# A change to a kernel

A Trainium2 kernel in raw Bass for eight cores. Each change is traced through the code before it is run; then its result is given, and at the end why.

## The inputs

From the reference program:

~~~python
D_MODEL = 2048
BATCH = 16
SEQ = 2048
DEPTH = 2
WIDTH_POOL = D_MODEL // 4
WIDTH_CONV = (3 * D_MODEL) // 8
WIDTH_SGU = D_MODEL - WIDTH_POOL - WIDTH_CONV
POOL_WINDOWS = (2, 4, 8, 16)
N_POOL_GROUPS = len(POOL_WINDOWS)
POOL_GROUP_DIM = WIDTH_POOL // N_POOL_GROUPS
CONV_WIDTH = 31
N_SGU_HEADS = 6
SGU_HEAD_DIM = WIDTH_SGU // N_SGU_HEADS
CHUNK = 128
D_FF = 4 * D_MODEL
IN_WIDTH = WIDTH_POOL + 2 * WIDTH_CONV + 2 * WIDTH_SGU
N_MOD = 6
LN_EPS = 1e-5
ALPHA = (2.0 * DEPTH) ** 0.25
BETA = (8.0 * DEPTH) ** -0.25
MOD_INIT = 0.5
kernel_name = 'hybrid_pool_conv_sgu_deepnorm_block'
def setup_inputs(seed: int = 0) -> dict:
    key = jax.random.key(seed)
    ks = jax.random.split(key, 24)
    f32 = jnp.float32
    nrm = lambda k, shape, s: jax.random.normal(k, shape, f32) * s
    L, D = DEPTH, D_MODEL
    return {
        'x': nrm(ks[0], (BATCH, SEQ, D), 1.0),
        'c': nrm(ks[1], (BATCH, D), 1.0),
        'w_mod': nrm(ks[2], (L, D, N_MOD * D), MOD_INIT * D ** -0.5),
        'b_mod': nrm(ks[3], (L, N_MOD * D), 0.02),
        'w_in': nrm(ks[4], (L, D, IN_WIDTH), D ** -0.5),
        'w_pool': nrm(ks[5], (L, N_POOL_GROUPS, POOL_GROUP_DIM, POOL_GROUP_DIM), POOL_GROUP_DIM ** -0.5),
        'ls_pool': 1.0 + nrm(ks[6], (L, WIDTH_POOL), 0.02),
        'conv_w': nrm(ks[7], (L, CONV_WIDTH, WIDTH_CONV), CONV_WIDTH ** -0.5),
        'conv_b': nrm(ks[8], (L, WIDTH_CONV), 0.02),
        'ln_conv_g': 1.0 + nrm(ks[9], (L, WIDTH_CONV), 0.02),
        'ln_conv_b': nrm(ks[10], (L, WIDTH_CONV), 0.02),
        'w_sgu': nrm(ks[11], (L, N_SGU_HEADS, CHUNK, CHUNK), CHUNK ** -0.5),
        'b_sgu': 1.0 + nrm(ks[12], (L, N_SGU_HEADS, CHUNK), 0.02),
        'ln_sgu_g': 1.0 + nrm(ks[13], (L, WIDTH_SGU), 0.02),
        'ln_sgu_b': nrm(ks[14], (L, WIDTH_SGU), 0.02),
        'w_out': nrm(ks[15], (L, D, D), BETA * D ** -0.5),
        'ln_mix_g': 1.0 + nrm(ks[16], (L, D), 0.02),
        'ln_mix_b': nrm(ks[17], (L, D), 0.02),
        'w_ff1': nrm(ks[18], (L, D, D_FF), D ** -0.5),
        'w_ff2': nrm(ks[19], (L, D_FF, D), BETA * D_FF ** -0.5),
        'ln_ff_g': 1.0 + nrm(ks[20], (L, D), 0.02),
        'ln_ff_b': nrm(ks[21], (L, D), 0.02),
    }
~~~

## The kernel

This version passes the check below. Parts that the changes do not touch are left out, as marked.

~~~python
import numpy as np
import concourse.bass as bass
import concourse.mybir as mybir
from concourse.bass_utils import run_bass_kernel_spmd
from contextlib import ExitStack
F32 = mybir.dt.float32
BF16 = mybir.dt.bfloat16
U8 = mybir.dt.uint8
I32 = mybir.dt.int32
F32R = mybir.dt.float32r
AF = mybir.ActivationFunctionType
ALU = mybir.AluOpType
D = 2048
KC = 16
T = 512
L_ALL = 2
# ... lines 17 to 21 left out
NCV = 12
# ... lines 23 to 28 left out
NGC = 192
NMU = NGC // 2
U_A, U_GV, U_ZU, U_OUT, U_F1, U_F2 = 0, 2, 8, 11, 19, 51
NU = 83
# ... lines 33 to 61 left out
class K:
    def __init__(self, nc, es):
        self.nc, self.es = nc, es
        self.dry = False
        self.eng = {}
        for name, h in (("pe", nc.tensor), ("act", nc.scalar), ("dve", nc.vector),
                        ("pool", nc.gpsimd), ("sp", nc.sync)):
            self.eng[name] = Eng(h, self.newsem("e_" + name), is_pe=(name == "pe"))
    def newsem(self, name):
        return Sem(self.es.enter_context(self.nc.semaphore(name)))
    def _waits(self, E, reads, writes):
        deps = {}
        def add(tk):
# ... lines 75 to 87 left out
        for s, v in deps.items():
            if s is E.sem and E.is_pe:
# ... lines 90 to 94 left out
    def op(self, eng, fn, reads=(), writes=(), inc=True):
# ... lines 96 to 104 left out
        for R in reads:
            if R.r.get(E.sem, 0) < v:
# ... lines 107 to 111 left out
    def dma(self, q, out, in_, reads, writes, sem, **kw):
# ... lines 113 to 128 left out
class Buf:
    def __init__(self, arena_ap, lo, nbytes, name):
        self.a, self.lo, self.nbytes, self.name = arena_ap, lo, nbytes, name
        self.reg = Region("sb", lo, lo + nbytes, name)
        self._subs = {}
    def v(self, dt, lo=0, n=None):
        esz = 4 if dt in (F32, I32, F32R) else (2 if dt == BF16 else 1)
        if n is None:
            n = (self.nbytes - lo) // esz
        return self.a[:, self.lo + lo:self.lo + lo + n * esz].bitcast(dt)
    def sub(self, lo, nbytes):
        key = (lo, nbytes)
        if key not in self._subs:
            self._subs[key] = Region("sb", self.lo + lo, self.lo + lo + nbytes, f"{self.name}[{lo}]")
        return self._subs[key]
class Bg:
    def __init__(self, items, s0, s1):
        self.items, self.s0, self.s1, self.done = items, s0, s1, 0
    def pump(self, i):
        want = len(self.items) * (i + 1 - self.s0) / float(self.s1 - self.s0)
        while self.done < len(self.items) and self.done < want:
            self.items[self.done]()
            self.done += 1
    def flush(self):
        while self.done < len(self.items):
            self.items[self.done]()
            self.done += 1
def build_program(npair):
# ... lines 157 to 159 left out
        return nc.dram_tensor(name, shape, dt, kind=kind).ap()
    x_d = dram("x", [ntile * 128, KC * T], F32, "ExternalInput")
    y_d = dram("y", [ntile * 128, KC * T], F32, "ExternalOutput")
# ... lines 163 to 173 left out
    xp_d = dram("xp", [ntile * 128, KC * T], F32, "Internal")
# ... lines 175 to 178 left out
    with es:
        k = K(nc, es)
        ARENA = 225088
        arena = es.enter_context(nc.sbuf_tensor("arena", [128, ARENA], U8))[:, :]
# ... lines 183 to 197 left out
        X = [alloc("xA", 32768), alloc("xB", 32768)]
        HT = [alloc("hA", 16384), alloc("hB", 16384)]
# ... lines 200 to 213 left out
        AT = [ualloc("aA", 576 * 4), ualloc("aB", 576 * 4)]
# ... lines 215 to 217 left out
        ACC = [alloc("accA", 2048), alloc("accB", 2048)]
        ACQ = [alloc("acqA", 2048), alloc("acqB", 2048)]
        SQ = [alloc(f"sq{i}", 2048) for i in range(2)]
        FT = [alloc(f"ft{i}", 576 * 4) for i in range(2)]
# ... lines 222 to 227 left out
        DER = alloc("der", 6 * L_ALL * 32 * 4)
# ... lines 229 to 240 left out
        BMD = alloc("bmd", NGC * 4)
# ... lines 242 to 256 left out
        x0sem = [k.newsem(f"x0s{i}") for i in range(8)]
        xsem = [k.newsem(f"xs{i}") for i in range(2)]
        psem = [k.newsem(f"ps{i}") for i in range(8)]
        hwsem = [k.newsem(f"hw{i}") for i in range(2)]
        hrsem = [k.newsem(f"hr{i}") for i in range(12)]
# ... lines 262 to 265 left out
        xT = [b_.v(F32).rearrange("p (k t) -> p k t", t=T) for b_ in X]
        hT = [b_.v(BF16).rearrange("p (k t) -> p k t", t=T) for b_ in HT]
        yT = [b_.v(BF16).rearrange("p (k t) -> p k t", t=T) for b_ in Y]
        h1T = [b_.v(BF16).rearrange("p (k t) -> p k t", t=T) for b_ in H1]
        UV = arena[:, U0:U0 + USIZE].bitcast(BF16)
        hg0 = HG[0].lo - U0
        assert HG[1].lo - HG[0].lo == 48 * HW * 2
        hg = UV[:, hg0 // 2:hg0 // 2 + 2 * 48 * HW].rearrange("p (b g t) -> p b g t", b=2, t=HW)
        vln = [b_.v(BF16).rearrange("p (b f) -> p b f", f=768) for b_ in VLN]
        aT = [b_.v(F32) for b_ in AT]
        ft = [b_.v(F32) for b_ in FT]
        a8s = [v.rearrange("q (p s) -> q p s", s=72) for v in aT]
        f8s = [v.rearrange("q (p s) -> q p s", s=72) for v in ft]
        sq = [b_.v(F32) for b_ in SQ]
        acc, acq = [b_.v(F32) for b_ in ACC], [b_.v(F32) for b_ in ACQ]
# ... lines 281 to 287 left out
        der = DER.v(F32)
        bmd = BMD.v(F32)
        def xr(b, kc):
            return X[b].sub(kc * 2048, 2048)
        def hr(b, kc):
            return HT[b].sub(kc * 1024, 1024)
        def yr(b, kc):
            return Y[b].sub(kc * 1024, 1024)
        def h1r(b, j):
            return H1[b].sub(j * 1024, 1024)
        def hgr(b, c):
            return HG[b].sub(c * 8 * HW * 2, 8 * HW * 2)
        SHM, S1M, GMA, SHF, S1F, GFA = range(6)
# ... lines 301 to 308 stand in the diff
                n = len(dreg)
                dreg[(kind, g)] = Region("dram", n, n + 1, f"{kind}{g}")
            return dreg[(kind, g)]
        order = []
        fetched = {}
        ring = {}
        usz = {"w": UE * 2, "z": ZE * 2, "c": CE * 2, "m": UE * 2, "k": KE * 4}
        def ring_reset():
# ... lines 317 to 327 stand in the diff
            while ring["issued"] < len(order):
                kind, g = order[ring["issued"]]
                n = usz[kind]
                spots = [s_ * SLOT for s_ in range(RING // SLOT) if all(a != s_ * SLOT for _, a in ring["live"])]
                if not spots:
                    return
                lo = min(spots, key=lambda a: ring["last"].get(a, -1))
                ring["last"][lo] = ring["issued"]
                i = ring["issued"]
                key = (lo, n)
# ... lines 338 to 342 left out
                if kind == "m":
                    k.dma("pool", buf.v(BF16), wmod_d[rows, :], [], [buf.reg], ringsw[s], max_dma_last_dim=8192)
                elif kind == "k":
                    k.dma("sp", buf.v(F32), wk_d[rows, :], [], [buf.reg], ringsem[s])
                else:
                    f_d, b_d = {"w": (wsl_d, wb_d), "z": (wz_d, wzb_d), "c": (wcv_d, wcvb_d)}[kind]
                    cnt = fetched.get((kind, g), 0)
                    fetched[(kind, g)] = cnt + 1
                    need = 1 if late_store(kind, g) else 0
                    if cnt <= need:
                        k.dma("pool", buf.v(BF16), f_d[rows, :], [], [buf.reg], ringsw[s], max_dma_last_dim=8192)
                        if cnt == need:
                            ring["st"][i] = (b_d[rows, :], kind, g, s)
                    else:
                        k.dma("sp", buf.v(BF16), b_d[rows, :], [dr(kind, g)], [buf.reg], ringsem[s])
                ring["live"].append((i, lo))
                ring["bufs"][i] = buf
                ring["issued"] += 1
        def w_get(kind, g):
            if k.dry:
                order.append((kind, g))
                return None
            i = ring["taken"]
            assert order[i] == (kind, g), (order[i], kind, g)
            ring_fill()
            assert ring["issued"] > i
            ring["taken"] += 1
            buf = ring["bufs"].pop(i)
            if i in ring["st"]:
                out, kind_, g_, s = ring["st"].pop(i)
                k.dma("sp", out, buf.v(BF16), [buf.reg], [dr(kind_, g_)], stsem[s])
# ... lines 374 to 379 left out
        def precast(kind, g):
            w = w_get(kind, g)
            w_free(w)
        def mm16(wv, e0, wreg, rhs, rregs, bank, bankr, ks=range(KC)):
# ... lines 384 to 389 left out
        def setup():
            for buf, src in ((C2, c2_d), (BMD, bmod_d), (PP, pp_d)):
                k.dma("sp", buf.v(F32), src, [], [buf.reg], csem)
            for b_ in (PP, C2, BMD):
                b_.reg.w = (csem, csem.count)
# ... lines 395 to 407 left out
        def setup2():
            k.op("pool", lambda: nc.gpsimd.iota(IOTA.v(I32, 0, 16), pattern=[[1, 8], [8, 2]], base=1,
                                                channel_multiplier=0), [], [IOTA.reg])
            k.op("dve", lambda: nc.vector.tensor_copy(out=IOTF.v(F32, 0, 16), in_=IOTA.v(I32, 0, 16)),
                 [IOTA.reg], [IOTF.reg])
            for g in range(4):
                k.op("dve", lambda g=g: nc.vector.tensor_scalar(
                    out=invc[:, g * 16:(g + 1) * 16], in0=IOTF.v(F32, 0, 16), scalar1=float(2 << g), scalar2=None,
                    op0=ALU.min), [IOTF.reg, INVC.reg], [INVC.reg])
            k.op("dve", lambda: nc.vector.reciprocal(out=invc, in_=invc), [INVC.reg], [INVC.reg])
        def layer_consts(l):
# ... lines 419 to 428 left out
            k.op("dve", lambda: nc.vector.scalar_tensor_tensor(
                out=wsm.rearrange("p (a t) -> p a t", t=128),
                in0=IOTF.v(F32).unsqueeze(1).to_broadcast([128, 6, 128]), scalar=PP.v(F32)[:, ROWI:ROWI + 1],
                in1=wsm.rearrange("p (a t) -> p a t", t=128), op0=ALU.is_ge, op1=ALU.mult),
# ... lines 433 to 435 left out
            for h0, nh in ((0, 4), (4, 2)):
# ... lines 437 to 440 left out
                for h in range(h0, h0 + nh):
                    k.op("dve", lambda h=h: nc.vector.scalar_tensor_tensor(
                        out=ch[:, h, :], in0=bank[:, (h - h0) * 128:(h - h0 + 1) * 128],
                        scalar=ppv("lnsb", l, h), in1=bsr[:, h * 128:(h + 1) * 128],
                        op0=ALU.mult, op1=ALU.add), [bankr, PP.reg, r], [CH.sub(h * 512, 512)])
            w_free(w)
        def mod_unit(u):
# ... lines 448 to 452 left out
            for c in range(2):
                for kc in range(KC):
                    e0 = (c * 16 + kc) * 128
                    k.op("pe", lambda c=c, kc=kc, e0=e0: nc.tensor.matmul(
                        bank[:, c * 2:c * 2 + 2], lhsT=wv[:, e0:e0 + 128], rhs=c2b[:, kc, :], start=(kc == 0),
                        stop=(kc == KC - 1)), [w[1].reg, C2B.reg], [bankr], inc=(kc == KC - 1))
            w_free(w)
            l, m, kc0 = u // 48, (u % 48) // 8, (u % 8) * 2
            sc = 1.0 / ALPHA if m in (2, 5) else 1.0
            a = ((l * 6 + m) * 16 + kc0) * 2
            k.op("dve", lambda: nc.vector.scalar_tensor_tensor(
# ... lines 464 to 502 stand in the diff
        def ln_stats_items(b, nfeat, ec, fp):
            inv = 1.0 / nfeat
            def sa():
                k.op("pe", lambda: nc.tensor.matmul(banks[SUMB], lhsT=onef, rhs=acc[b], start=True, stop=True),
                     [ONEF.reg, ACC[b].reg], [bank_r[SUMB]])
                k.op("pe", lambda: nc.tensor.matmul(banks[SQB], lhsT=onef, rhs=acq[b], start=True, stop=True),
                     [ONEF.reg, ACQ[b].reg], [bank_r[SQB]])
            def sb():
                k.op("act", lambda: nc.scalar.activation(out=acc[b], in_=banks[SUMB], func=AF.Square, scale=inv),
                     [bank_r[SUMB]], [ACC[b].reg])
            def sc():
                k.op("dve", lambda: nc.vector.scalar_tensor_tensor(
                    out=acc[b], in0=banks[SQB], scalar=inv, in1=acc[b], op0=ALU.mult, op1=ALU.subtract),
# ... lines 516 to 522 left out
        def main_ln_items(b, l, gname, bname, after):
            items = [nop] + ln_stats_items(b, float(D), 1, True)
            def norm(kc):
                k.op("dve", lambda: nc.vector.scalar_tensor_tensor(
                    out=xT[b][:, kc, :], in0=banks[SUMB], scalar=-1.0 / D, in1=xT[b][:, kc, :],
                    op0=ALU.mult, op1=ALU.add), [xr(b, kc), bank_r[SUMB]], [xr(b, kc)])
                k.op("dve", lambda: nc.vector.tensor_tensor(
                    out=xT[b][:, kc, :], in0=banks[SQB], in1=xT[b][:, kc, :], op=ALU.mult),
                    [xr(b, kc), bank_r[SQB]], [xr(b, kc)])
            def aff(kc):
                k.op("act", lambda: nc.scalar.activation(
                    out=xT[b][:, kc, :], in_=xT[b][:, kc, :], func=AF.Identity,
                    scale=ppv(gname, l, kc), bias=ppv(bname, l, kc)), [xr(b, kc), PP.reg], [xr(b, kc)])
            for kc in range(KC):
                items.append(lambda kc=kc: (norm(kc), aff(kc)))
                if after[kc] is not None:
                    items.append(after[kc])
# ... lines 540 to 554 stand in the diff
                k.op("act", lambda: nc.scalar.activation(out=acq[b], in_=xT[b][:, 0, :], func=AF.Square),
                     [xr(b, 0)], [ACQ[b].reg])
                return
            k.op("act", lambda: nc.scalar.activation(out=sq[i], in_=xT[b][:, oc, :], func=AF.Square),
                 [xr(b, oc)], [SQ[i].reg])
            p0, r0 = (xT[b][:, 0, :], xr(b, 0)) if oc == 1 else (acc[b], ACC[b].reg)
            k.op("pool", lambda: nc.gpsimd.tensor_tensor(out=acc[b], in0=p0, in1=xT[b][:, oc, :], op=ALU.add),
# ... lines 562 to 570 stand in the diff
            hold = {}
            def shared(key, kind, g, begin, end, body):
                if begin:
                    hold[key] = w_get(kind, g)
                if k.dry:
                    return
                w = hold[key]
                body(w)
                if end:
                    w_free(w)
            def in_chunk(b, unit, half, evict, begin, end):
                def body(w):
                    bank, bankr = nextbank()
                    mm16(w[1].v(BF16), half * 2048, w[1].reg, lambda kc: hT[b][:, kc, :],
                         lambda kc: hr(b, kc), bank, bankr)
                    evict(bank, bankr)
                shared("in", "w", l * NU + unit, begin, end, body)
            def ev_gate(b, c):
                def f(bank, bankr):
                    k.op("act", lambda: nc.scalar.activation(out=ft[b][:, 0:T], in_=bank, func=AF.Sigmoid),
                         [bankr], [FT[b].reg])
                return f
            def ev_val(b, c):
                def f(bank, bankr):
                    k.op("dve", lambda: nc.vector.tensor_tensor(
                        out=HP[b].v(BF16), in0=bank, in1=ft[b][:, 0:T], op=ALU.mult),
                        [bankr, FT[b].reg], [HP[b].reg])
                    r0 = (b * 6 + c) * 128
                    k.dma("sp", hs_d[r0:r0 + 128, :].rearrange("(p c) (g s) -> (c g) p s", p=8, g=8),
                          HP[b].v(BF16).rearrange("q (p s) -> q p s", s=64),
                          [HP[b].reg], [dr("hs", b * 6 + c)], hwsem[b])
                return f
            def hg_load(b, c):
                r0 = (b * 6 + c) * 128
                k.dma("sp", hg[:, b, c * 8:c * 8 + 8, HALO:HW],
                      hs_d[r0:r0 + 128, :].rearrange("q (g s) -> q g s", s=64),
                      [dr("hs", b * 6 + c)], [hgr(b, c)], hrsem[b * 6 + c])
            def hg_halo():
                for b in range(2):
                    rr = [hgr(b, c) for c in range(6)]
                    if first:
                        k.op("pool", lambda: nc.gpsimd.memset(hg[:, b, :, 0:HALO:4], 0.0), [], rr)
                    else:
                        k.op("pool", lambda: nc.gpsimd.tensor_copy(out=hg[:, b, :, 0:HALO:4], in_=hhalo[:, b]),
                             [HHALO.sub(b * 384, 384)], rr)
            def hg_fill(b, c):
                g = slice(c * 8, c * 8 + 8)
                k.op("dve", lambda: nc.vector.tensor_copy(
                    out=hg[:, b, g, 0:16].rearrange("q g (j t) -> q g j t", t=4)[:, :, :, 1:4],
                    in_=hg[:, b, g, HW - 16:HW].rearrange("q g (j t) -> q g j t", t=4)[:, :, :, 0:3]),
                    [hgr(b, c)], [hgr(b, c)])
            def hg_save():
# ... lines 623 to 625 left out
            def conv(u):
# ... lines 627 to 647 left out
                k.dma("sp", cs_d[c * 128:(c + 1) * 128, i * 512:(i + 1) * 512], CO[i].v(BF16),
                      [CO[i].reg], [dr("cs", u)], cwsem[i])
            def yc_load(b, c):
                k.dma("sp", yT[b][:, 4 + c, :].rearrange("q (p s) -> q p s", s=64),
                      cs_d[c * 128:(c + 1) * 128, :].rearrange(
                          "(p c) (g b s) -> (c g) p b s", p=8, g=8, b=2)[:, :, b, :],
                      [dr("cs", 2 * c), dr("cs", 2 * c + 1)], [yr(b, 4 + c)], crsem[b * 6 + c])
# ... lines 655 to 657 left out
            def csq(b, c):
                v, vr = csb(b, c)
                k.op("act", lambda: nc.scalar.activation(out=v, in_=yT[b][:, 4 + c, :], func=AF.Square),
                     [yr(b, 4 + c)], [vr])
            def cstats(b, c):
                v, vr = csb(b, c)
                k.op("pe", lambda: nc.tensor.matmul(banks[SUMB], lhsT=oneb, rhs=yT[b][:, 4 + c, :],
                                                   start=(c == 0), stop=(c == 5)),
                     [ONEB.reg, yr(b, 4 + c)], [bank_r[SUMB]], inc=(c == 5))
                k.op("pe", lambda: nc.tensor.matmul(banks[SQB], lhsT=oneb, rhs=v, start=(c == 0), stop=(c == 5)),
                     [ONEB.reg, vr], [bank_r[SQB]], inc=True)
# ... lines 669 to 672 left out
            def conv_ln_items(b):
                items = ln_stats_items(b, 768.0, 0, False)
                def nrm(c):
                    o = cnb(b, c)
                    ov = o.v(F32, 0, T)
                    k.op("dve", lambda: nc.vector.scalar_tensor_tensor(
                        out=ov, in0=banks[SUMB], scalar=-1.0 / 768.0, in1=yT[b][:, 4 + c, :],
                        op0=ALU.mult, op1=ALU.add), [yr(b, 4 + c), bank_r[SUMB]], [o.reg])
                    k.op("dve", lambda: nc.vector.tensor_tensor(out=ov, in0=banks[SQB], in1=ov, op=ALU.mult),
                         [o.reg, bank_r[SQB]], [o.reg])
                return items + [lambda c=c: nrm(c) for c in range(6)]
            def conv_act(b):
                for c in range(6):
                    o = cnb(b, c)
                    k.op("act", lambda c=c, o=o: nc.scalar.activation(
                        out=yT[b][:, 4 + c, :], in_=o.v(F32, 0, T), func=AF.Silu,
                        scale=ppv("lncg", l, c), bias=ppv("lncb", l, c)), [o.reg, PP.reg], [yr(b, 4 + c)])
            def ev_a(b, g):
                def f(bank, bankr):
# ... lines 692 to 707 left out
                    src, srcr = a8, AT[b].reg
                    def add(dst, dstr, src, srcr, po, so, pi, si, np_, ns):
# ... lines 710 to 714 left out
                    while c < w:
                        dst, dstr = f8s[i % 2], FT[i % 2].reg
# ... lines 717 to 721 left out
                        src, srcr = dst, dstr
# ... lines 723 to 740 left out
            def pmm(b, g):
                if k.dry:
                    return
                bank, bankr = nextbank()
                k.op("pe", lambda: nc.tensor.matmul(bank, lhsT=wpb[:, g, :], rhs=yT[b][:, g, :], start=True,
                                                   stop=True), [WPB.reg, yr(b, g)], [bankr])
                k.op("act", lambda: nc.scalar.activation(
                    out=yT[b][:, g, :], in_=bank, func=AF.Identity, scale=ppv("ls", l, g), bias=0.0),
                    [bankr, PP.reg], [yr(b, g)])
# ... lines 750 to 755 left out
            def zv(b, tb, i):
# ... lines 757 to 777 left out
            def zfin(b, tb):
# ... lines 779 to 795 left out
            def ev_zu(b, h):
                def f(bank, bankr):
                    k.op("act", lambda: nc.scalar.activation(out=yT[b][:, 10 + h, :], in_=bank, func=AF.Gelu),
                         [bankr], [yr(b, 10 + h)])
                return f
            def sgu(b, h):
# ... lines 802 to 804 left out
                for tb in range(4):
                    k.op("pe", lambda tb=tb: nc.tensor.matmul(
                        bank[:, tb * 128:(tb + 1) * 128], lhsT=vln[b][:, tb, h * 128:(h + 1) * 128],
                        rhs=wmt[:, h, :], start=True, stop=True),
                        [VLN[b].sub(tb * 1536, 1536), WMT.reg], [bankr], inc=(tb == 3))
                k.op("dve", lambda: nc.vector.scalar_tensor_tensor(
                    out=ft[b][:, 0:T].rearrange("p (b t) -> p b t", t=128),
                    in0=bank.rearrange("p (b t) -> p b t", t=128),
                    scalar=ppv("lnsg", l, h), in1=ch[:, h, :].unsqueeze(1).to_broadcast([128, 4, 128]),
                    op0=ALU.mult, op1=ALU.add), [bankr, PP.reg, CH.sub(h * 512, 512)], [FT[b].reg])
                k.op("dve", lambda: nc.vector.tensor_tensor(
                    out=yT[b][:, 10 + h, :].rearrange("q (r b) -> q b r", b=4),
                    in0=ft[b][:, 0:T].rearrange("q (b r) -> q b r", b=4),
                    in1=yT[b][:, 10 + h, :].rearrange("q (r b) -> q b r", b=4), op=ALU.mult),
                    [FT[b].reg, yr(b, 10 + h)], [yr(b, 10 + h)])
            def out_chunk(b, oc, begin, end):
                def body(w):
                    bank, bankr = nextbank()
                    mm16(w[1].v(BF16), (oc % 2) * 2048, w[1].reg, lambda kc: yT[b][:, kc, :],
                         lambda kc: yr(b, kc), bank, bankr)
                    resid(b, l, GMA, oc, bank, bankr, oc % 2, True)
                shared("out", "w", l * NU + U_OUT + oc // 2, begin, end, body)
            def ff1(b, j, begin, end):
                def body(w):
                    bank, bankr = nextbank()
                    mm16(w[1].v(BF16), (j % 2) * 2048, w[1].reg, lambda kc: hT[b][:, kc, :],
                         lambda kc: hr(b, kc), bank, bankr)
                    f = st["f"] % 2
                    st["f"] += 1
                    k.op("act", lambda: nc.scalar.activation(out=ft[f][:, 0:T], in_=bank, func=AF.Square),
                         [bankr], [FT[f].reg])
                    k.op("dve", lambda: nc.vector.scalar_tensor_tensor(
                        out=h1T[b][:, j % 32, :], in0=bank, scalar=0.0, in1=ft[f][:, 0:T], op0=ALU.is_gt,
                        op1=ALU.mult), [bankr, FT[f].reg], [h1r(b, j % 32)])
                shared("ff", "w", l * NU + U_F1 + j // 2, begin, end, body)
            def ff2(b, oc, half, begin, end):
                def body(w):
                    bank, bankr = nextbank()
                    mm16(w[1].v(BF16), 0, w[1].reg, lambda j: h1T[b][:, j, :], lambda j: h1r(b, j),
# ... lines 844 to 976 stand in the diff
        for dry in (True, False):
            k.dry = dry
            st["rr"] = 0
            st["f"] = 0
            ring_reset()
            program()
        assert ring["taken"] == len(order)
    return nc
def _chunk_a(W, col):
    return W[:, col:col + 128].reshape(16, 128, 128).transpose(1, 0, 2).reshape(128, 2048)
def _units_for_layer(w_in, conv_w, w_out, w_ff1, w_ff2):
    u = np.zeros((NU, 128, UE), np.float32)
# ... lines 989 to 992 left out
    for ci, col in enumerate(cols):
        u[U_A + ci // 2][:, (ci % 2) * 2048:(ci % 2 + 1) * 2048] = _chunk_a(w_in, col)
    for oc in range(16):
        u[U_OUT + oc // 2][:, (oc % 2) * 2048:(oc % 2 + 1) * 2048] = _chunk_a(w_out, oc * 128)
    for j in range(64):
        u[U_F1 + j // 2][:, (j % 2) * 2048:(j % 2 + 1) * 2048] = _chunk_a(w_ff1, j * 128)
    for oc in range(16):
        v = w_ff2[:, oc * 128:(oc + 1) * 128].reshape(64, 128, 128).transpose(1, 0, 2).reshape(128, 8192)
        u[U_F2 + oc * 2] = v[:, :4096]
        u[U_F2 + oc * 2 + 1] = v[:, 4096:]
    z = np.stack([w_in[:, 2816 + 256 * i:3072 + 256 * i].reshape(16, 128, 256).transpose(1, 0, 2).reshape(128, ZE)
                  for i in range(3)])
    cv = np.zeros((NCV, 8, 16, 4, 5, 8, 16), np.float32)
    taps = conv_w.reshape(31, 6, 16, 2, 4)
    ci = np.arange(16)
    for d in range(5):
        for pi in range(8):
            for po in range(8):
                lag = 8 * d + po - pi
                if 0 <= lag <= 30:
                    t = taps[30 - lag].transpose(0, 2, 3, 1).reshape(NCV, 4, 16)
                    for c in range(16):
                        cv[:, pi, c, :, d, po, c] = t[:, :, c]
    return u, z, cv.reshape(NCV, 128, CE)
def _prep_shared(inp):
    f = lambda a: np.ascontiguousarray(np.asarray(a, dtype=np.float32))
    uz = [_units_for_layer(f(inp["w_in"][l]), f(inp["conv_w"][l]), f(inp["w_out"][l]), f(inp["w_ff1"][l]),
                           f(inp["w_ff2"][l])) for l in range(L_ALL)]
# ... lines 1021 to 1030 left out
    names = dict(lncg="ln_conv_g", lncb="ln_conv_b", lnsg="ln_sgu_g", lnsb="ln_sgu_b", ls="ls_pool",
                 lnmg="ln_mix_g", lnmb="ln_mix_b", lnfg="ln_ff_g", lnfb="ln_ff_b")
# ... lines 1033 to 1065 left out
~~~

## The check

Each version is built for the chip and then run in the instruction-level simulator with its race detector on. The run must end, and the outputs must be finite and agree with the reference within bounds. A version can fail by a data race, a semaphore race, a deadlock, NaN or inf, wrong values, a read of memory that it has not written, or a refusal by the build. The simulator fills memory that was never written with NaN and refuses most reads of bytes that still belong to an earlier tile.

## Change 1, to the kernel above

~~~diff
--- before.py
+++ after.py
@@ -301,8 +301,8 @@
         def dsc(m, l, kc, b):
             a = ((l * 6 + m) * 16 + kc) * 2 + b
             return der[:, a:a + 1]
-        def derr(m, l):
-            return DER.sub((l * 6 + m) * 128, 128)
+        def derr(m, l, kc):
+            return DER.sub((l * 6 + m) * 128 + kc // 2 * 16, 16)
         dreg = {}
         def dr(kind, g):
             if (kind, g) not in dreg:
@@ -317,11 +317,9 @@
             ring.update(issued=0, taken=0, live=[], bufs={}, last={}, st={})
             fetched.clear()
         def late_store(kind, g):
-            if kind == "z":
-                return g < 3
             if kind == "c":
                 return g < NCV
-            return g < U_F1
+            return kind == "w" and U_F1 <= g % NU < U_F1 + 8
         def ring_fill():
             if k.dry:
                 return
@@ -464,39 +462,48 @@
                 out=der[:, a:a + 4].rearrange("p (c b) -> p c b", b=2),
                 in0=bank[:, 0:4].rearrange("p (c b) -> p c b", b=2), scalar=sc,
                 in1=bmd[:, 2 * u:2 * u + 2].unsqueeze(2).to_broadcast([128, 2, 2]),
-                op0=ALU.mult, op1=ALU.add), [bankr, BMD.reg], [derr(m, l)])
+                op0=ALU.mult, op1=ALU.add), [bankr, BMD.reg], [derr(m, l, kc0)])
         def mod_items(units):
             return [lambda u=u: mod_unit(u) for u in units]
-        def xsrc(l):
-            return x_d if l == 0 else xp_d
-        def xreads(l, b, p, q):
-            return [] if l == 0 else [dr("xp", (b * npair + p) * 4 + q)]
-        def x_load(l, b, p, q):
-            r0 = (b * npair + p) * 128
-            k.dma("sp", X[b].v(F32, q * 8192, 2048), xsrc(l)[r0:r0 + 128, q * 2048:(q + 1) * 2048],
-                  xreads(l, b, p, q), [xr(b, q * 4 + j) for j in range(4)], x0sem[b * 4 + q])
-        def x_park(l, b, p, q):
-            r0 = (b * npair + p) * 128
-            dst = y_d if l == L_ALL - 1 else xp_d
-            k.dma("act", dst[r0:r0 + 128, q * 2048:(q + 1) * 2048], X[b].v(F32, q * 8192, 2048),
+        def xsrc(ph, b, q):
+            if ph[0] == "M" and ph[1] == 0:
+                return x_d, []
+            return xp_d, [dr("xp", (b * npair + ph[2]) * 4 + q)]
+        def x_load(ph, b, q):
+            r0 = (b * npair + ph[2]) * 128
+            src, rr = xsrc(ph, b, q)
+            k.dma("sp", X[b].v(F32, q * 8192, 2048), src[r0:r0 + 128, q * 2048:(q + 1) * 2048],
+                  rr, [xr(b, q * 4 + j) for j in range(4)], x0sem[b * 4 + q])
+        def x_park(ph, b, q):
+            r0 = (b * npair + ph[2]) * 128
+            last = ph[0] == "F" and ph[1] == L_ALL - 1
+            k.dma("act", (y_d if last else xp_d)[r0:r0 + 128, q * 2048:(q + 1) * 2048], X[b].v(F32, q * 8192, 2048),
                   [xr(b, q * 4 + j) for j in range(4)],
-                  [dr("y" if l == L_ALL - 1 else "xp", (b * npair + p) * 4 + q)], psem[b * 4 + q])
-        def h_op(b, l, msc, msh, kc, src, srcr):
+                  [dr("y" if last else "xp", (b * npair + ph[2]) * 4 + q)], psem[b * 4 + q])
+        def h_op(b, l, msc, msh, kc, src, srcr, eng="act"):
+            rr = [srcr, derr(msc, l, kc), derr(msh, l, kc)]
+            if eng == "dve":
+                k.op("dve", lambda: nc.vector.tensor_scalar(
+                    out=hT[b][:, kc, :], in0=src, scalar1=dsc(msc, l, kc, b), scalar2=dsc(msh, l, kc, b),
+                    op0=ALU.mult, op1=ALU.add), rr, [hr(b, kc)])
+                return
             k.op("act", lambda: nc.scalar.activation(
                 out=hT[b][:, kc, :], in_=src, func=AF.Identity, scale=dsc(msc, l, kc, b), bias=dsc(msh, l, kc, b)),
-                [srcr, derr(msc, l), derr(msh, l)], [hr(b, kc)])
+                rr, [hr(b, kc)])
         def h_items(b, l, msc, msh):
             return [lambda kc=kc: h_op(b, l, msc, msh, kc, xT[b][:, kc, :], xr(b, kc)) for kc in range(KC)]
-        def hstream_items(l, p):
+        def hstream_items(ph):
             seq = [(b, kc) for b in range(2) for kc in range(KC)]
+            msc, msh = (S1M, SHM) if ph[0] == "M" else (S1F, SHF)
             def ld(i):
                 b, kc = seq[i]
-                r0 = (b * npair + p) * 128
-                k.dma("sp", ft[i % 2][:, 0:T], xsrc(l)[r0:r0 + 128, kc * T:(kc + 1) * T],
-                      xreads(l, b, p, kc // 4), [FT[i % 2].reg], xsem[i % 2])
+                r0 = (b * npair + ph[2]) * 128
+                src, rr = xsrc(ph, b, kc // 4)
+                k.dma("sp", ft[i % 2][:, 0:T], src[r0:r0 + 128, kc * T:(kc + 1) * T],
+                      rr, [FT[i % 2].reg], xsem[i % 2])
             def use(i):
                 b, kc = seq[i]
-                h_op(b, l, S1M, SHM, kc, ft[i % 2][:, 0:T], FT[i % 2].reg)
+                h_op(b, ph[1], msc, msh, kc, ft[i % 2][:, 0:T], FT[i % 2].reg)
                 if i + 2 < len(seq):
                     ld(i + 2)
             return [lambda: (ld(0), ld(1))] + [lambda i=i: use(i) for i in range(len(seq))]
@@ -540,15 +547,17 @@
             return items
         def ln_mix_items(b, l):
             return main_ln_items(b, l, "lnmg", "lnmb", h_items(b, l, S1F, SHF))
-        def ln_ff_items(b, l, p):
+        def pend_items(i, b):
+            kind, l, p = phases[i]
             after = [None] * KC
             for q in range(4):
-                after[q * 4 + 3] = lambda q=q: x_park(l, b, p, q)
-            return main_ln_items(b, l, "lnfg", "lnfb", after)
+                after[q * 4 + 3] = lambda q=q: x_park(phases[i], b, q)
+            g, be = ("lnmg", "lnmb") if kind == "M" else ("lnfg", "lnfb")
+            return main_ln_items(b, l, g, be, after)
         def resid(b, l, gm, oc, bank, bankr, i, stat):
             k.op("dve", lambda: nc.vector.scalar_tensor_tensor(
                 out=xT[b][:, oc, :], in0=bank, scalar=dsc(gm, l, oc, b), in1=xT[b][:, oc, :],
-                op0=ALU.mult, op1=ALU.add), [bankr, xr(b, oc), derr(gm, l)], [xr(b, oc)])
+                op0=ALU.mult, op1=ALU.add), [bankr, xr(b, oc), derr(gm, l, oc)], [xr(b, oc)])
             if not stat:
                 return
             if oc == 0:
@@ -562,9 +571,11 @@
                  [r0, xr(b, oc)], [ACC[b].reg])
             k.op("pool", lambda: nc.gpsimd.tensor_tensor(out=acq[b], in0=acq[b], in1=sq[i], op=ALU.add),
                  [ACQ[b].reg, SQ[i].reg], [ACQ[b].reg])
-        def pair(n):
-            l, p = n // npair, n % npair
+        def phase(i):
+            kind, l, p = phases[i]
             first = p == 0
+            prev = phases[i - 1] if i else None
+            nxt = phases[i + 1] if i + 1 < len(phases) else None
             ticks, att, bgs = [], {}, []
             def at(t, fn):
                 att.setdefault(t, []).append(fn)
@@ -844,133 +855,149 @@
                          bank, bankr, range(32))
                     resid(b, l, GFA, oc, bank, bankr, b, half == 1)
                 shared("ff", "w", l * NU + U_F2 + oc * 2 + half, begin, end, body)
-            for c in range(6):
-                for half, ev in ((0, ev_gate), (1, ev_val)):
+            if kind == "M":
+                for c in range(6):
+                    for half, ev in ((0, ev_gate), (1, ev_val)):
+                        for b in range(2):
+                            ticks.append(lambda b=b, c=c, half=half, ev=ev: in_chunk(
+                                b, U_GV + c, half, ev(b, c), half == 0 and b == 0, half == 1 and b == 1))
                     for b in range(2):
-                        ticks.append(lambda b=b, c=c, half=half, ev=ev: in_chunk(
-                            b, U_GV + c, half, ev(b, c), half == 0 and b == 0, half == 1 and b == 1))
-                for b in range(2):
-                    at(4 * c + 5, lambda b=b, c=c: hg_load(b, c))
-                    at(4 * c + 9, lambda b=b, c=c: hg_fill(b, c))
-                at(4 * c + 10, lambda c=c: conv(2 * c))
-                at(4 * c + 12, lambda c=c: conv(2 * c + 1))
-                for b in range(2):
-                    at(4 * c + 14, lambda b=b, c=c: yc_load(b, c))
-            at(33, hg_save)
-            for g in range(4):
-                for b in range(2):
-                    ticks.append(lambda b=b, g=g: in_chunk(
-                        b, U_A + g // 2, g % 2, ev_a(b, g), g % 2 == 0 and b == 0, g % 2 == 1 and b == 1))
-                    at(32 + 2 * g + b, lambda b=b, g=g: pmm(b, g))
-            for i in range(3):
-                for tb in range(4):
+                        at(4 * c + 5, lambda b=b, c=c: hg_load(b, c))
+                        at(4 * c + 9, lambda b=b, c=c: hg_fill(b, c))
+                    at(4 * c + 10, lambda c=c: conv(2 * c))
+                    at(4 * c + 12, lambda c=c: conv(2 * c + 1))
                     for b in range(2):
-                        ticks.append(lambda b=b, tb=tb, i=i: zv(b, tb, i))
-                        if i == 2:
-                            at(49 + 2 * tb + b, lambda b=b, tb=tb: zfin(b, tb))
-            for h in range(0, 6, 2):
-                for b in range(2):
-                    for h_ in (h, h + 1):
-                        ticks.append(lambda b=b, h=h_: in_chunk(
-                            b, U_ZU + h // 2, h % 2, ev_zu(b, h), h % 2 == 0 and b == 0, h % 2 == 1 and b == 1))
-                        at(min(67, len(ticks)), lambda b=b, h=h_: sgu(b, h))
-            for c in range(6):
-                at(34 + c, lambda c=c: csq(0, c))
-                at(36 + c, lambda c=c: cstats(0, c))
-                at(50 + c, lambda c=c: csq(1, c))
-                at(52 + c, lambda c=c: cstats(1, c))
-            at(57, lambda: conv_act(0))
-            at(67, lambda: conv_act(1))
-            assert len(ticks) == 68
-            bgs.append(Bg(conv_ln_items(0), 42, 49))
-            bgs.append(Bg(conv_ln_items(1), 58, 66))
-            if n == 0:
+                        at(4 * c + 14, lambda b=b, c=c: yc_load(b, c))
+                at(33, hg_save)
+                for g in range(4):
+                    for b in range(2):
+                        ticks.append(lambda b=b, g=g: in_chunk(
+                            b, U_A + g // 2, g % 2, ev_a(b, g), g % 2 == 0 and b == 0, g % 2 == 1 and b == 1))
+                        at(32 + 2 * g + b, lambda b=b, g=g: pmm(b, g))
+                for i in range(3):
+                    for tb in range(4):
+                        for b in range(2):
+                            ticks.append(lambda b=b, tb=tb, i=i: zv(b, tb, i))
+                            if i == 2:
+                                at(49 + 2 * tb + b, lambda b=b, tb=tb: zfin(b, tb))
+                for h in range(0, 6, 2):
+                    for b in range(2):
+                        for h_ in (h, h + 1):
+                            ticks.append(lambda b=b, h=h_: in_chunk(
+                                b, U_ZU + h // 2, h % 2, ev_zu(b, h), h % 2 == 0 and b == 0, h % 2 == 1 and b == 1))
+                            at(min(67, len(ticks)), lambda b=b, h=h_: sgu(b, h))
+                for c in range(6):
+                    at(34 + c, lambda c=c: csq(0, c))
+                    at(36 + c, lambda c=c: cstats(0, c))
+                    at(50 + c, lambda c=c: csq(1, c))
+                    at(52 + c, lambda c=c: cstats(1, c))
+                at(57, lambda: conv_act(0))
+                at(67, lambda: conv_act(1))
+                assert len(ticks) == 68
+                bgs.append(Bg(conv_ln_items(0), 42, 49))
+                bgs.append(Bg(conv_ln_items(1), 58, 66))
+                if nxt == ("F", l, p):
+                    for b in range(2):
+                        for oc in range(KC):
+                            ticks.append(lambda b=b, oc=oc: out_chunk(b, oc, oc % 2 == 0, oc % 2 == 1))
+                    bgs.append(Bg(ln_mix_items(0, l), 84, 99))
+                else:
+                    for oc in range(KC):
+                        for b in range(2):
+                            ticks.append(lambda b=b, oc=oc: out_chunk(
+                                b, oc, oc % 2 == 0 and b == 0, oc % 2 == 1 and b == 1))
+                    bgs.append(Bg(hstream_items(nxt), 69, 98))
+                assert len(ticks) == 100
+                xl = (36, 60)
+                own = i == 0
+                hg_halo()
+            else:
+                own = prev == ("M", l, p)
+                if own:
+                    bgs.append(Bg(ln_mix_items(1, l), 0, 14))
+                    for j in range(16):
+                        ticks.append(lambda j=j: ff1(0, j, j % 2 == 0, j % 2 == 1))
+                for j in range(16 if own else 0, 32):
+                    for b in range(2):
+                        ticks.append(lambda b=b, j=j: ff1(
+                            b, j, j % 2 == 0 and b == 0, j % 2 == 1 and b == 1))
+                if own:
+                    for j in range(16):
+                        ticks.append(lambda j=j: ff1(1, j, j % 2 == 0, j % 2 == 1))
+                assert len(ticks) == 64
                 for oc in range(KC):
                     for b in range(2):
-                        ticks.append(lambda b=b, oc=oc: out_chunk(b, oc, oc % 2 == 0 and b == 0, oc % 2 == 1 and b == 1))
-            else:
-                for b in range(2):
+                        ticks.append(lambda b=b, oc=oc: ff2(b, oc, 0, b == 0, b == 1))
+                for j in range(32, 64):
+                    for b in range(2):
+                        ticks.append(lambda b=b, j=j: ff1(
+                            b, j, j % 2 == 0 and b == 0, j % 2 == 1 and b == 1))
+                assert len(ticks) == 160
+                if nxt is None:
+                    for b in range(2):
+                        for oc in range(KC):
+                            ticks.append(lambda b=b, oc=oc: ff2(b, oc, 1, True, True))
+                    bgs.append(Bg(pend_items(i, 0), 176, 190))
+                else:
                     for oc in range(KC):
-                        ticks.append(lambda b=b, oc=oc: out_chunk(b, oc, oc % 2 == 0, oc % 2 == 1))
-            assert len(ticks) == 100
-            if n == 0:
-                at(99, lambda: [f() for f in ln_mix_items(0, l)])
-            else:
-                bgs.append(Bg(ln_mix_items(0, l), 84, 99))
-            bgs.append(Bg(ln_mix_items(1, l), 100, 114))
-            for j in range(16):
-                ticks.append(lambda j=j: ff1(0, j, j % 2 == 0, j % 2 == 1))
-            for j in range(16, 32):
-                for b in range(2):
-                    ticks.append(lambda b=b, j=j: ff1(b, j, j % 2 == 0 and b == 0, j % 2 == 1 and b == 1))
-            for j in range(16):
-                ticks.append(lambda j=j: ff1(1, j, j % 2 == 0, j % 2 == 1))
-            assert len(ticks) == 164
-            for oc in range(KC):
-                for b in range(2):
-                    ticks.append(lambda b=b, oc=oc: ff2(b, oc, 0, b == 0, b == 1))
-            assert len(ticks) == 196
-            for j in range(32, 64):
-                for b in range(2):
-                    ticks.append(lambda b=b, j=j: ff1(b, j, j % 2 == 0 and b == 0, j % 2 == 1 and b == 1))
-            assert len(ticks) == 260
-            lastpair = n == L_ALL * npair - 1
-            if lastpair:
-                for b in range(2):
-                    for oc in range(KC):
-                        ticks.append(lambda b=b, oc=oc: ff2(b, oc, 1, True, True))
-                bgs.append(Bg(ln_ff_items(0, l, p), 276, 290))
-            else:
-                for oc in range(KC):
-                    for b in range(2):
-                        ticks.append(lambda b=b, oc=oc: ff2(b, oc, 1, b == 0, b == 1))
-                bgs.append(Bg(hstream_items((n + 1) // npair, (n + 1) % npair), 260, 290))
-            assert len(ticks) == 292
-            if n > 0:
-                pl, pp_ = (n - 1) // npair, (n - 1) % npair
-                bgs.append(Bg(ln_ff_items(0, pl, pp_) + ln_ff_items(1, pl, pp_), 0, 31))
-                bgs.append(Bg([lambda b=b, q=q: x_load(l, b, p, q) for b in range(2) for q in range(4)], 36, 60))
-            extra = []
-            if n == 0:
-                bgs.append(Bg(mod_items(range(16, 27)), 2, 66))
-                bgs.append(Bg(mod_items(range(27, 40)), 68, 98))
-                bgs.append(Bg(mod_items(range(40, 48)), 108, 158))
-                bgs.append(Bg([lambda u=u: precast("w", U_GV + u) for u in range(6)], 198, 258))
-            if l == 0 and n > 0:
-                mu = {1: range(48, 72), 2: range(72, 96)} if npair > 2 else {1: range(48, 96)}
-                if n in mu:
-                    bgs.append(Bg(mod_items(mu[n]), 118, 258))
-                if n == npair - 1:
+                        for b in range(2):
+                            ticks.append(lambda b=b, oc=oc: ff2(b, oc, 1, b == 0, b == 1))
+                    bgs.append(Bg(hstream_items(nxt), 160, 190))
+                assert len(ticks) == 192
+                xl = (44, 60)
+            if not own:
+                bgs.append(Bg(pend_items(i - 1, 0) + pend_items(i - 1, 1), 0, 31 if kind == "M" else 40))
+                bgs.append(Bg([lambda b=b, q=q: x_load(phases[i], b, q) for b in range(2) for q in range(4)], *xl))
+            if phases[i] == ("M", 0, 0):
+                bgs.append(Bg(mod_items(range(16, 24)), 22, 64))
+                at(20, lambda: layer_consts(0))
+            if phases[i] == ("M", 0, 1):
+                bgs.append(Bg(mod_items(range(24, 40)), 24, 82))
+            if kind == "F" and l == 0:
+                nf = [q for q in phases if q[0] == "F" and q[1] == 0]
+                fi = nf.index(phases[i])
+                if fi == 0:
+                    bgs.append(Bg(mod_items(range(40, 48)), 16, 60))
+                if fi == 1:
+                    bgs.append(Bg(mod_items(range(48, 72) if npair > 2 else range(48, 96)), 20, 158))
+                if fi == 2:
+                    bgs.append(Bg(mod_items(range(72, 96)), 20, 158))
+                if fi == npair - 1:
                     bgs.append(Bg([lambda g=g: precast("w", NU + g) for g in range(U_F1)]
                                   + [lambda g=g: precast("z", 3 + g) for g in range(3)]
-                                  + [lambda g=g: precast("c", NCV + g) for g in range(NCV)], 120, 258))
-                    at(259, lambda: layer_consts(1))
-            hg_halo()
-            for i, f in enumerate(ticks):
+                                  + [lambda g=g: precast("c", NCV + g) for g in range(NCV)], 20, 158))
+                    at(159, lambda: layer_consts(1))
+            for t, f in enumerate(ticks):
                 f()
-                for a in att.get(i, ()):
+                for a in att.get(t, ()):
                     a()
                 for b_ in bgs:
-                    if i >= b_.s0:
-                        b_.pump(i)
+                    if t >= b_.s0:
+                        b_.pump(t)
             for b_ in bgs:
                 b_.flush()
-            assert max(att) < len(ticks)
+            assert not att or max(att) < len(ticks)
+        order0 = [("M", 0, 0), ("M", 0, 1), ("F", 0, 1), ("F", 0, 0)]
+        for p in range(2, npair):
+            order0 += [("M", 0, p), ("F", 0, p)]
+        phases = list(order0)
+        for p in range(npair):
+            phases += [("M", 1, p), ("F", 1, p)]
         def program():
             setup()
-            for b in range(2):
-                for q in range(4):
-                    x_load(0, b, 0, q)
-            for u in range(16):
+            for q in range(4):
+                for b in range(2):
+                    x_load(phases[0], b, q)
+            setup2()
+            for u in range(8):
                 mod_unit(u)
-            setup2()
-            layer_consts(0)
-            for b in range(2):
-                for it in h_items(b, 0, S1M, SHM):
-                    it()
-            for n in range(L_ALL * npair):
-                pair(n)
-            for it in ln_ff_items(1, L_ALL - 1, npair - 1):
+                mod_unit(8 + u)
+                for kc in (2 * u, 2 * u + 1):
+                    for b in range(2):
+                        h_op(b, 0, S1M, SHM, kc, xT[b][:, kc, :], xr(b, kc), "act" if b == 0 else "dve")
+            for i in range(len(phases)):
+                phase(i)
+            for it in pend_items(len(phases) - 1, 1):
                 it()
             for s_ in psem:
                 k.wait_final(s_)
~~~

### Trace

1. The hunks, in order.
 - `derr` gains `kc`: 16-byte sub-regions of DER in place of 128-byte ones.
 - `late_store` is true for "c" with g < 12 and for "w" units with 19 <= g % 83 < 27.
 - `mod_unit` passes `kc0` to `derr`.
 - `xsrc`, `x_load`, `x_park` and `hstream_items` take a phase tuple. `h_op` gains a DVE form.
 - `ln_ff_items` becomes `pend_items(i, b)`, which looks up `phases[i]`.
 - `resid` passes `oc` to `derr`.
 - `pair(n)` becomes `phase(i)` with `kind, l, p = phases[i]`, `prev` and `nxt`.
 - The body is split into an M branch (100 ticks) and an F branch (192 ticks). The background items are regrouped, and the tick loop uses `t`.
 - `program` interleaves `mod_unit` with `h_op` and then runs the phases.

2. `derr`: does the region match the bytes written? `mod_unit` writes `der[:, a:a + 4]` with a = ((l*6+m)*16+kc0)*2, so the byte offset is (l*6+m)*128 + kc0*8. The region starts at (l*6+m)*128 + (kc//2)*16. For kc0 = 2 both give 16, and for kc0 = 14 both give 112. Readers at kc = 2 and kc = 3 get the same region, so this is consistent.

3. `late_store`: can a bf16 copy be read before its store is issued? The store is issued in `w_get`, while the load is issued earlier by `ring_fill`. In ("F",0,1) units 19..26 are taken for b=0, units 27..34 for both, then 19..26 again for b=1. The first fetch has cnt 0 with need 1, and the second has cnt 1 and stores. The next fetch is a phase later, 48 ff2/ff1 units away or more. Out units are stored in ("M",0,0), where b is shared, and fetched twice in ("M",0,1) as copies. Layer 1 units 0..18 are precast in the last layer-0 F phase. The order holds.

4. DVE `h_op`: `tensor_scalar` with two [128,1] fp32 pointer scalars. The Trainium skill's page on DVE scalar operands asks that two pointer scalars share a dtype, and both come from `der`, which is F32. Input and output are in SBUF. In `program`, at u=0 units 0 and 8 write SHM and S1M for kc 0 and 1 before those are used, and at u=7 units 7 and 15 cover kc 14 and 15. This part is legal and ordered.

5. The intended phase order, with npair taken as 4: M00, M01, F01, F00, M02, F02, and so on. M00's x is meant to be parked during M01, F00's h comes from xp during F01, and F00's x is reloaded at ticks 44..60, before ff2 at tick 64. By tuple this plan holds together. Its branches, however, depend on `i` keeping the phase index, so that name is the next thing to trace.

6. Who assigns `i` inside `phase(i)`? `prev` and `nxt` are computed at the top from the parameter. In the M branch stands `for i in range(3):` with `ticks.append(lambda b=b, tb=tb, i=i: zv(b, tb, i))`. This loop is in the body of `phase` itself, not in a nested function, so it rebinds the parameter. The lambdas capture 0, 1, 2 by default and are sound, but after the loop `i` is 2. The old function took `n`, so the same loop was harmless there. The new tick loop was renamed to `t`, but it runs later and restores nothing.

7. First trip, M00, entered with i = 0. After the zv loop i = 2.
 - `own = i == 0` gives False.
 - `if not own:` is therefore taken, and `pend_items(i - 1, 0) + pend_items(i - 1, 1)` is `pend_items(1, ...)`, built from ("M",0,1), over ticks 0..31.
 - `x_load(phases[i], b, q)` uses `phases[2]`, which is ("F",0,1), so xp rows of p=1 are loaded into X at ticks 36..60.
 - `if phases[i] == ("M", 0, 0)` compares ("F",0,1), so neither `mod_items(range(16, 24))` nor `layer_consts(0)` is scheduled.
 
 The branch meant for ("M",0,1) is dead in the same way: in M01 the loop again leaves i = 2, and mods 24..39 never run.

8. Does the build notice? The dry pass and the real pass take identical branches, so `order` agrees and `assert order[i] == (kind, g)` holds. `ticks` still counts 68 and 100, and `max(att)` stays below 100. All indices into `phases` exist. No printed assertion catches the change, and missing waits are not the issue, since every operation still goes through the region tracker.

9. What runs first in M00? The `pend_items(1, 0)` list starts with `nop`, then `sa` from `ln_stats_items`. With 16 norm items, 4 parks, and at least `nop` and the stats for each b, the list holds roughly 50 items. At t = 0 `want` is about 50/31, so `nop` and `sa` both run after the first in_chunk. `sa` issues `nc.tensor.matmul(banks[SUMB], lhsT=onef, rhs=acc[b], ...)`, then the same with `acq[b]`.

10. Has anything written ACC or ACQ by then? Among the printed lines the writers are `resid` with `stat` and `ln_stats_items`. `resid` in M00 first runs at tick 68. The printed parts of `setup`, `setup2`, `mod_unit` and `h_op` do not touch them. Some of `setup` (lines 395 to 407) is left out, but the old program had no reason to fill these accumulators, since oc 0 and 1 start them. So `sa` multiplies never-written SBUF, filled with NaN, into SUMB and SQB.

11. Where does it go? `sb` squares SUMB into acc, `sc` subtracts, and `norm` writes NaN into all 16 chunks of `xT[0]`. `aff` follows and `x_park` sends them to xp for p = 1; b = 1 follows likewise. X is then reloaded from those NaN rows. Even without this, `resid` at tick 68 would read GMA from `der`, units 16..23, which no `mod_unit` wrote. WPB, read by `pmm` at tick 32, and WMT and CH, read by `sgu`, would also lack `layer_consts(0)`.

12. Remaining places. The F branch loops over `j`, `oc` and `b` only, so `i` survives there. FT is free for hstream in M from tick 69, after the last `sgu` at 67, and in F from 160, after the last ff1 at 159. No space grows and no new semaphore is made.

13. Weighing: the rebound `i` is certain on every schedule and is met at tick 0 of the first phase. It takes the form of an unwritten read that the NaN fill turns into NaN in PSUM and then in X. No race, hang or build refusal precedes it in the printed lines. The forecast is NaN on the way. The near alternative is that the same access is reported as a read of never-written memory.

Verdict before the run: it produces NaN or inf (chance of passing: 3 in 100).

### Result

The version read memory that it had not written, or went out of bounds.

~~~text
RuntimeError: Attempt to read data for sbuf tensor arena (id: 6) accessed memory that's uninitialized
~~~

## Trying a fix

Steps 6 to 10 found this fault: `for i in range(3):` rebinds the parameter of `phase`, so the first phase runs background work meant for another. The uninitialized read in `arena` is likely ACC, at `sa`. The loop needs its own name.

~~~diff
--- before.py
+++ after.py
@@ -875,9 +875,9 @@
                             b, U_A + g // 2, g % 2, ev_a(b, g), g % 2 == 0 and b == 0, g % 2 == 1 and b == 1))
                         at(32 + 2 * g + b, lambda b=b, g=g: pmm(b, g))
-                for i in range(3):
+                for zi in range(3):
                     for tb in range(4):
                         for b in range(2):
-                            ticks.append(lambda b=b, tb=tb, i=i: zv(b, tb, i))
-                            if i == 2:
+                            ticks.append(lambda b=b, tb=tb, zi=zi: zv(b, tb, zi))
+                            if zi == 2:
                                 at(49 + 2 * tb + b, lambda b=b, tb=tb: zfin(b, tb))
                 for h in range(0, 6, 2):
~~~

With `zi`, `i` stays the phase index: phase 0 has `own` true, schedules units 16 to 23 and `layer_consts(0)`, and ("M", 0, 1) parks ("M", 0, 0). The patch adds no space or semaphore. The intended schedule now runs for the first time, so a hidden second fault is possible, chiefly `layer_consts(0)` at tick 20, whose scratch is partly left out. The printed order of mods, parks and loads holds for npair 4, so a pass is likely. Chance of passing: 80 in 100.

The patched version passed the check.

The run confirms that naming the loop's variable `zi` cures the fault, with no overlap and no part of the change given up; the patched version was not run on a chip. It does not show that ACC was the buffer, which stayed a guess. Another place to mend, if `npair` is 2: the stream in ("F", 0, 0) for ("M", 1, 0) reads `xp` before ("F", 0, 0) is parked.

## Why change 1 failed

The deciding rule is Python scoping, seen in the code: a plain `for` loop binds its variable in the function whose body holds it, and here that variable is the parameter. The same loop stood in the passing kernel, protected there because the function was `pair(n)`.

A chip would be harmed too (not run): `layer_consts(0)` and units 16 to 23 are never scheduled, so `resid` scales by unwritten `der`.

The trace in hindsight. The cause was right, but the forecast kind was not: NaN was forecast, while the run stopped at an uninitialized read, which step 13 kept only as "near alternative". Step 6 decided it, and step 7 drew out the effects.

Step 10 is false in "multiplies never-written SBUF, filled with NaN, into SUMB and SQB": the read itself was refused. Step 11 is false for this run in "`norm` writes NaN into all 16 chunks" and in "X is then reloaded from those NaN rows", since the run ended at the refused read. Step 13 is false in "an unwritten read that the NaN fill turns into NaN in PSUM and then in X".

Step 10 also rested on the left-out lines of `setup`, and step 9's "roughly 50 items" partly on left-out stats lines. The result agrees with both but does not name ACC. The missing constants share this cause, and the patched version schedules them again.

To carry over. When a function's parameter is given a new name, check every plain `for` loop and every other assignment in that function's own body for a rebinding of that name before the parameter's later reads. Where the first wrong access reads bytes nobody wrote, the simulator can refuse that read, as here, before any NaN spreads.
